# A change to a kernel

A Trainium2 kernel in Tile. Each change is traced through the code before it is run; then its result is given, and at the end why.

## The inputs

From the reference program:

~~~python
D_MODEL = 2048
BATCH = 1
SEQ = 256
DEPTH = 2
CHUNK = 64
Q_BLOCK = 128
EPS = 1e-6
ROPE_THETA = 10000.0
A_HEAD = 64
A_DIM = 3 * D_MODEL // 8
A_HEADS = A_DIM // A_HEAD
DECAY_LORA = max(32, int(round(1.8 * D_MODEL ** 0.5 / 32)) * 32)
AAA_LORA = max(32, int(round(1.8 * D_MODEL ** 0.5 / 32)) * 32)
GATE_LORA = max(32, int(round(0.6 * D_MODEL ** 0.8 / 32)) * 32)
RW_IN = 3 * A_DIM + DECAY_LORA + AAA_LORA + GATE_LORA
GN_EPS = 64e-5
B_QK = 64
B_V = 2 * B_QK
B_DIM = 3 * D_MODEL // 8
B_HEADS = B_DIM // B_V
B_IN = 2 * (B_HEADS * 2 * B_QK) + B_DIM
C_GROUP = 16
C_DIM = D_MODEL // 4
C_GROUPS = C_DIM // C_GROUP
C_STATE = 64
N_BRANCH = 3
N_IN = RW_IN + B_IN + C_DIM + N_BRANCH * D_MODEL
D_FF = ((8 * D_MODEL // 3) + 255) // 256 * 256
CONV_W = 3
kernel_name = 'hybrid_rwkv7_diffattn_s5_convglu_trunk'
~~~

The reference program's inputs, by name, type and shape:

~~~text
x: float32 [1, 256, 2048]
positions: int32 [1, 256]
norm_mix: float32 [2, 2048]
norm_ffn: float32 [2, 2048]
w_in: float32 [2, 2048, 11712]
b_gate: float32 [2, 6144]
rw_mix: float32 [2, 2752]
rw_w0: float32 [2, 768]
rw_w2: float32 [2, 96, 768]
rw_a0: float32 [2, 768]
rw_a2: float32 [2, 96, 768]
rw_g2: float32 [2, 256, 768]
rw_k_k: float32 [2, 768]
rw_k_a: float32 [2, 768]
rw_r_k: float32 [2, 12, 64]
rw_ln_w: float32 [2, 768]
rw_ln_b: float32 [2, 768]
da_lq1: float32 [2, 64]
da_lk1: float32 [2, 64]
da_lq2: float32 [2, 64]
da_lk2: float32 [2, 64]
da_subln: float32 [2, 128]
s5_lam_re: float32 [2, 32, 64]
s5_lam_im: float32 [2, 32, 64]
s5_log_dt: float32 [2, 32]
s5_b_re: float32 [2, 32, 64, 16]
s5_b_im: float32 [2, 32, 64, 16]
s5_c_re: float32 [2, 32, 16, 64]
s5_c_im: float32 [2, 32, 16, 64]
s5_d: float32 [2, 512]
s5_glu_w: float32 [2, 512, 512]
s5_glu_b: float32 [2, 512]
proj_a: float32 [2, 768, 2048]
proj_b: float32 [2, 768, 2048]
proj_c: float32 [2, 512, 2048]
w_out: float32 [2, 2048, 2048]
ffn_up: float32 [2, 2048, 11264]
ffn_conv: float32 [2, 3, 5632]
ffn_down: float32 [2, 5632, 2048]
norm_final: float32 [2048]
~~~

## The kernel

This version passes the check below. Parts that the changes do not touch are left out, as marked.

~~~python
import math
import numpy as np
import concourse.bass as bass
from concourse import mybir
F32 = mybir.dt.float32
F32R = mybir.dt.float32r
I32 = mybir.dt.int32
BF16 = mybir.dt.bfloat16
AF = mybir.ActivationFunctionType
ALU = mybir.AluOpType
AX = mybir.AxisListType
PSUM = bass.MemoryType.PSUM
# ... lines 13 to 31 left out
P_D, P_GB, P_NM, P_NF, P_SUB, P_CV2 = 58, 62, 66, 82, 98, 99
# ... lines 33 to 58 left out
    for _ in range(n - 1):
# ... lines 60 to 84 left out
class Trunk:
# ... lines 86 to 90 left out
        self.log, self.born, self.live = {}, {}, {}
# ... lines 92 to 97 left out
        self.roped = self.started = self.broken = False
# ... lines 99 to 130 left out
        for (key, sp), (_, write) in zip(spans, refs):
# ... lines 132 to 139 left out
    at = property(lambda self: self.t["A"])
# ... lines 141 to 150 left out
    def mm(self, out, lhsT, rhs, start, stop):
        n = self._n(rhs)
        dur = n / 2.4 + 2
        if rhs.dtype == F32:
            dur = max(53.0, n / 0.6 + 4)
            if rhs.shape[0] <= 64 and out.shape[0] <= 64:
                dur *= 0.5
            self.broken = True
        self.clock("P", dur, [out], [lhsT, rhs])
        self.nc.tensor.matmul(out, lhsT=lhsT, rhs=rhs, start=start, stop=stop, skip_group_check=True)
# ... lines 161 to 166 left out
    def tt(self, out, a, b, op, eng=None):
        if eng is None:
            self.clock("V", self.DVE_OP + 1.04 * self._n(out), [out], [a, b])
            self.nc.vector.tensor_tensor(out=out, in0=a, in1=b, op=op)
        else:
            self.clock("G", 140 + 2.2 * self._n(out), [out], [a, b])
            self.nc.gpsimd.tensor_tensor(out=out, in0=a, in1=b, op=op)
    def add(self, out, a, b, eng=None):
        self.tt(out, a, b, ALU.add, eng)
    def sub(self, out, a, b, eng=None):
        self.tt(out, a, b, ALU.subtract, eng)
    def mul(self, out, a, b, eng=None):
        self.tt(out, a, b, ALU.mult, eng)
# ... lines 180 to 183 left out
    def ts(self, out, a, s1, op0, s2=None, op1=None):
# ... lines 185 to 198 left out
    def scan(self, out, a, b):
        self.clock("V", self.DVE_OP + 1.04 * self._n(out), [out], [a, b])
        self.nc.vector.tensor_tensor_scan(out=out, data0=a, data1=b, initial=0.0, op0=ALU.mult, op1=ALU.add)
# ... lines 202 to 227 left out
    def tile(self, pool, shape, dt=F32, tag=None, bufs=None):
        if isinstance(pool, Carve):
            return pool.take(shape, dt)
        x = pool.tile(list(shape), dt, tag=tag, name=self.name(tag), bufs=bufs)
        live = self.live.setdefault((pool.name, tag), [])
        live.append(x.tensor.name)
        if len(live) > (bufs or 1):
            k = live.pop(0)
            self.born[live[-1]] = max([self.born.get(k, 0.0)] + [r[1] + self.HOP for r in self.log.pop(k, ())])
        return x
    def psum(self, tag, banks=1, bufs=1):
        return self.tile(self.pp, [128, 512 * banks], F32, tag, bufs)
# ... lines 240 to 242 left out
        for _ in range(3):
# ... lines 244 to 284 left out
    def hold(self, ns):
        t = self.pt + ns
        while self.pt < t:
            yield
    def hold_pool(self):
        t = self.t["G"] + self.HOP
        while self.pt < t:
            yield
# ... lines 293 to 320 left out
    def finish(self, g):
        self.flush()
        self.drain(g)
    def drain(self, g):
        while g in self.sides:
# ... lines 326 to 334 left out
    def gemm_tm(self, xh, xl, kt, cols, evac, end=None):
        tok = [slice(128 * t, 128 * t + 128) for t in range(2)]
# ... lines 337 to 407 left out
    pc = property(lambda self: self.prm[self.l][0])
# ... lines 409 to 418 left out
    def setup(self):
        nc, A = self.nc, self.A
        self.base = self.tc.alloc_tile_pool(name="base", bufs=1)
        self.pp = self.tc.alloc_tile_pool(name="psum", bufs=1, space=PSUM)
# ... lines 423 to 431 left out
        for _ in range(8):
# ... lines 433 to 504 left out
    def split_psum(self, hi, lo, ps, scale):
        self.copy(hi, ps, scale)
        self.stt(lo, ps, scale, hi.bitcast(F32), ALU.mult, ALU.subtract)
    def x_transpose(self, n, gain):
        XH, XL = self.XH, self.XL
        for h in range(2):
            ps = self.psum("s%d" % (2 * (n % 2) + h)).rearrange("p (q c) -> p q c", c=256)
# ... lines 512 to 519 left out
            for q in range(2):
                self.stt(XL[:, k + q, :], ps[:, q, :], gain[:, k + q:k + q + 1], XH.bitcast(F32)[:, k + q, :],
                         ALU.mult, ALU.subtract)
    def norm_end(self):
        ms = self.tile(self.base, [128, 2], tag="ms", bufs=2)
        tmp = self.tile(self.base, [128, 2], tag="mst", bufs=2)
        self.rs = self.tile(self.base, [128, 2], tag="rs", bufs=2)
# ... lines 527 to 529 left out
    def norm_bc(self):
        dg = self.tile(self.base, [128, 2, 128], tag="junk")
# ... lines 532 to 534 left out
        ps = self.psum("s0")
        self.mm(ps[:, 0:256], self.ones, dg.rearrange("p t c -> p (t c)"), True, True)
        self.RB = self.tile(self.base, [128, 256], tag="rb")
        self.copy(self.RB, ps[:, 0:256])
    def norm_tail(self):
        yield
        self.norm_end()
        yield from self.norm_bc()
    def last_chunk(self, gain):
        yield
        yield from self.x_transpose(NCH - 1, gain)
    def stage_end(self, n, gain):
        if n < NCH - 1:
            self.pend.append((self.side(self.x_transpose(n, gain)), 2 * n))
        else:
            self.pend.append((self.side(self.last_chunk(gain)), 2 * n))
            self.pend_norm = self.side(self.norm_tail())
    def due(self, kg):
        for g, d in self.pend:
            if d <= kg:
                self.finish(g)
        self.pend = [e for e in self.pend if e[1] > kg]
    def side(self, g):
        self.sides.append(g)
        return g
    def run_now(self, g):
        for _ in g:
            pass
    def ffn(self, l):
# ... lines 564 to 571 left out
        if not last:
            prg = self.params_side = self.side(self.params(l + 1))
            ahead = self.side(self.s5_ahead(l + 1, [self.tile(pool, [128, 1024], tag=t) for t in names[:-10:-1]]))
        def evac(n, ps):
            j, val = n // 2, n % 2
            rb = self.RB.unsqueeze(1).to_broadcast([128, 4, 256])
# ... lines 578 to 592 left out
            else:
# ... lines 594 to 597 left out
                for c, t in ((hi, "h"), (lo, "l")):
                    c.append(self.tile(pool, [128, 4, 256], F32R, tag=f"a{t}{j}"))
                self.copy(hi[j], cv)
                yield
                self.sub(lo[j], cv, hi[j].bitcast(F32))
# ... lines 603 to 605 left out
        if not last:
            self.finish(prg)
            gain = self.prm[l + 1][0][:, P_NM:P_NM + 16]
            self.norm_start()
        else:
            self.ssq = self.tile(self.base, [128, 2, NCH], tag="ssq", bufs=2)
        def final_gain(n):
            g = self.tile(self.base, [128, 512], tag="bg", bufs=2)
            self.dma("gpsimd", out=g, in_=self.A["norm_final"][512 * n:512 * n + 512].unsqueeze(0)
                     .to_broadcast([128, 512]))
            return g
        def evac_d(n, ps):
# ... lines 618 to 626 left out
            else:
# ... lines 628 to 630 left out
                if n == NCH - 2:
                    gain3.append(final_gain(n + 1))
# ... lines 633 to 637 left out
    def finale(self, t, ps, g):
        last = self.X[NCH - 1][:, t, :]
        self.add(last, ps[:, t, :], last)
        self.act(self.tile(self.base, [128, 512], tag="junk"), last, AF.Square, accum=self.ssq[:, t, NCH - 1:NCH])
        ms, tmp, rs = (self.tile(self.base, [128, 2], tag=n, bufs=2)[:, 0:1] for n in ("ms", "mst", "rs"))
# ... lines 643 to 655 left out
    def exp_to(self, out, x, pool, n):
# ... lines 657 to 659 left out
        self.ts(k, k, MAGIC, ALU.subtract)
# ... lines 661 to 663 left out
        yield "go"
        for f in (720, 120, 24, 6, 2, 1):
            self.stt(q, q, 1.0 / f, r, ALU.add, ALU.mult)
        yield "go"
        self.ts(r, k, 0.5, ALU.mult, MAGIC, ALU.add)
        self.ts(r, r, MAGIC, ALU.subtract)
        self.sub(k, k, r)
# ... lines 671 to 675 left out
    def reduce_angle(self, a, pool, n, big):
        def turns(k, x, unit):
            self.ts(k, x, 1.0 / unit, ALU.mult, MAGIC, ALU.add)
            self.ts(k, k, MAGIC, ALU.subtract)
        def take(x, k, c, src=None):
            self.stt(x, k, -c, x if src is None else src, ALU.mult, ALU.add)
        k = self.tile(pool, [128, n], tag="rak")
        if big:
# ... lines 684 to 689 left out
            yield "go"
# ... lines 691 to 694 left out
            yield "go"
# ... lines 696 to 704 left out
    def rope_tables(self):
        nc = self.nc
        pool = Carve(self.tile(self.base, [128, 1024], tag="th"))
# ... lines 708 to 715 left out
        yield from self.reduce_angle(ang.rearrange("p t c -> p (t c)"), pool, 64, True)
        yield
        self.cosr = self.tile(self.base, [128, 2, 32], tag="cosr")
        self.sinr = self.tile(self.base, [128, 2, 32], tag="sinr")
        self.cos_sin(self.cosr, self.sinr, ang)
        self.roped = True
    def s5_prepare(self, l, keep, pool, big, scratch):
        A = self.A
        T = lambda shape, tag: self.tile(pool, shape, F32, tag)
        flat = lambda shape, tag: self.tile(keep, shape, F32, tag)
        bt, ct = (flat([128, 1024], n).rearrange("p (x k c) -> p x k c", x=2, k=4) for n in ("bt", "ct"))
        ew = self.tile(self.base, [128, 3, 16], tag="er", bufs=2)
# ... lines 728 to 745 left out
        while not self.started:
            yield
        self.vcopy(pr[64:80, :].rearrange("p (a s) -> p a s", a=2),
                   ld[64:80, :].unsqueeze(2).to_broadcast([16, 2, 64]))
        yield
        ps = self.psum("s2")
# ... lines 752 to 758 left out
        yield from self.exp_to(dt, ldt, pool, 16)
        self.mul(t0, lr, dt)
        yield from self.exp_to(er, t0, pool, 16)
# ... lines 762 to 764 left out
        yield from self.reduce_angle(t0, pool, 16, True)
# ... lines 766 to 769 left out
        yield "go"
        yield from self.reduce_angle(ang.rearrange("p m j -> p (m j)"), pool, 128, False)
# ... lines 772 to 786 left out
        yield "go"
# ... lines 788 to 793 left out
        self.sub(t0, t0, t1)
        self.mul(fi, t0, den)
        yield
        b16 = lambda v: v.unsqueeze(2).to_broadcast([128, 16, 16])
        u0, u1 = T([128, 16, 16], "u0"), T([128, 16, 16], "u1")
        bn = big(0).rearrange("p (x j a c) -> p x j a c", x=2, j=16, a=2)
        bm = self.con[:, C_BM:C_BM + 2].unsqueeze(1).unsqueeze(3).to_broadcast([128, 16, 2, 16])
        for x, (p0, q0, p1, q1, op) in enumerate(((br, fr, bi, fi, ALU.subtract), (bi, fr, br, fi, ALU.add))):
            self.mul(u0, p0, b16(q0))
            self.mul(u1, p1, b16(q1))
            self.tt(u0, u0, u1, op)
            self.mul(bn[:, x], u0.unsqueeze(2).to_broadcast([128, 16, 2, 16]), bm)
            yield
        cn = big(1).rearrange("p (x k a s) -> p x k a s", x=2, k=4, a=2)
        cm = self.con[:, C_CM:C_CM + 2].unsqueeze(1).unsqueeze(3).to_broadcast([128, 4, 2, 64])
        for x, c in enumerate((cr, ci)):
            self.mul(cn[:, x], c.unsqueeze(2).to_broadcast([128, 4, 2, 64]), cm)
            yield "go"
        for x in range(2):
            ps = self.psum("s2")
# ... lines 814 to 817 left out
            self.copy(bt[:, x].rearrange("p k c -> p (k c)"), ps)
            ps = self.psum("s3")
# ... lines 820 to 822 left out
            self.copy(ct[:, x].rearrange("p k c -> p (k c)"), ps, -1.0 if x else 1.0)
        ec, es = big(0), big(1)
        c, d = (e.rearrange("p (j t) -> p j t", j=16) for e in (ec, es))
        self.gset(c[:, :, 0:1], 1.0)
        self.gset(d[:, :, 0:1], 0.0)
        for lv in range(6):
            m = 2 ** lv
            m1, m2 = (v[:, 0:16 * m].rearrange("p (j t) -> p j t", j=16) for v in scratch)
            pb = lambda w: w[:, lv, :].unsqueeze(2).to_broadcast([128, 16, m])
            c0, d0 = c[:, :, 0:m], d[:, :, 0:m]
            self.mul(m1, c0, pb(pwr))
            self.mul(m2, d0, pb(pwi))
            self.sub(c[:, :, m:2 * m], m1, m2)
            yield "go"
            self.mul(m1, c0, pb(pwi))
            self.mul(m2, d0, pb(pwr))
            self.add(d[:, :, m:2 * m], m1, m2)
            yield "go"
        return bt, ct, ec, es, ew
    def s5_ahead(self, l, tiles):
        while self.pend or self.pend_norm is not None:
            yield
        keep, pool = Carve(*tiles[0:2]), Carve(*tiles[2:6])
        bt, ct, ec, es, self.ew = yield from self.s5_prepare(
            l, keep, pool, lambda n: tiles[6 + n], [tiles[8][:, 512 * i:512 * i + 512] for i in range(2)])
        for i, v in enumerate((bt, ct)):
            self.dma("gpsimd", out=self.d_s5[i], in_=v.rearrange("p x k c -> p (x k c)"))
            self.dma("gpsimd", out=self.d_s5[2 + i], in_=(ec, es)[i])
        yield from self.hold_pool()
    def s5(self, l):
        alloc = lambda n: self.tc.alloc_tile_pool(name=f"{n}{l}", bufs=1, side="right", reuse_waits="tile")
        pool = keep = alloc("s5")
        T = lambda shape, tag, bufs=None: self.tile(pool, shape, F32, tag, bufs)
        big = lambda n: self.tile(self.base, [128, 1024], F32, f"x{n}")
        if l == 0:
            pool = alloc("s5p")
            bt, ct, ec, es, ew = yield from self.s5_prepare(
                l, keep, pool, big, [self.BE[:, 2 * i:2 * i + 2, :].rearrange("p a b -> p (a b)") for i in range(2)])
            pool.release()
        else:
            ew = self.ew
            bt, ct = (T([128, 1024], n).rearrange("p (x k c) -> p x k c", x=2, k=4) for n in ("bt", "ct"))
            ec, es = big(0), big(1)
            for i, v in enumerate((bt, ct)):
                self.dma("gpsimd", out=v.rearrange("p x k c -> p (x k c)"), in_=self.d_s5[i])
                self.dma("gpsimd", out=(ec, es)[i], in_=self.d_s5[2 + i])
            yield
        pool = alloc("s5m")
        decay = big(3)
        dv = decay.rearrange("p (j t) -> p j t", j=16)
        self.gset(dv[:, :, 0:1], 0.0)
        self.gcopy(dv[:, :, 1:64], ew[:, 0, :].unsqueeze(2).to_broadcast([128, 16, 63]))
        yield
        while "zc" not in self.done:
# ... lines 877 to 946 stand in the diff
                for i in range(2):
                    self.mul(ctmp[:, i], zj[:, :, :, 63], w(1 + i))
# ... lines 949 to 970 stand in the diff
        self.sub(self.ycl, yg, self.ych.bitcast(F32))
        self.done.add("yg")
    def za_evac(self, zt, db):
        rb = self.RB
        tiles = [("r", p) for p in range(6)] + [("k", p) for p in range(6)] + [("v", p) for p in range(6)]
        def evac(n, ps):
            parts = [(0, 4, 128)] if n < 4 else [(0, 2, 128)] if n == 4 else [(0, 2, 96), (2, 2, 128)]
            for m0, nm, w in parts:
                self.mul(zt[0:w, m0:m0 + nm, 1:257], ps[0:w, m0:m0 + nm, :],
                         rb[0:w].unsqueeze(1).to_broadcast([w, nm, 256]))
            yield
            vs = []
            for m0, nm, w in parts:
                for m in range(m0, m0 + nm):
                    if n < 5:
                        kind, p = tiles[4 * n + m]
                        c = P_MIX + 4 * n + m
                        dst = (self.RA[:, p, 1, :] if kind == "r" else self.K[:, p, :] if kind == "k"
                               else db[:, m, :])
                        if kind == "v":
                            vs.append((m, p))
                    else:
                        c = (P_ZW, P_ZA, P_ZG, P_ZG + 1)[m]
                        dst = (self.ZW[0:96], self.ZA[0:96], self.ZG[:, 0, :], self.ZG[:, 1, :])[m]
                    self.copy(db[0:w, m, :], zt[0:w, m, 0:256], self.pc[0:w, c:c + 1])
                    self.stt(dst, zt[0:w, m, 1:257], self.pm[0:w, c:c + 1], db[0:w, m, :], ALU.mult, ALU.add)
            for i in range(0, len(vs), 2):
                yield
                ps2 = self.psum("s0").rearrange("p (m t c) -> p m t c", m=2, t=2)
# ... lines 1000 to 1009 left out
    def rwkv(self, l):
        nc, A = self.nc, self.A
        RA, K, BE, VT = self.RA, self.K, self.BE, self.VT
        con, pc, ph = self.con, self.pc, self.ph
        bm = con[:, C_BM:C_BM + 2]
        while "za" not in self.done or "yg" not in self.done:
            yield
        pool = self.tc.alloc_tile_pool(name=f"ew{l}", bufs=1, reuse_waits="tile")
        T = lambda shape, tag, dt=F32, bufs=None: self.tile(pool, shape, dt, tag, bufs)
# ... lines 1019 to 1027 left out
        rs, rt = T([128, 2, 12], "rs12"), T([128, 2, 12], "rt12")
        ps = None
        for p0 in range(0, 6, 2):
            sq = [T([128, 256], "t%s" % i) for i in "wa"]
            for i in range(2):
                p = p0 + i
                self.act(sq[i], K[:, p, :], AF.Square, scale=pc[:, P_KK + p:P_KK + p + 1])
            yield
            ps = ps or self.psum("s1")
            for i in range(2):
                p = p0 + i
                for t in range(2):
                    self.mm(ps[:, 12 * t + 2 * p:12 * t + 2 * p + 2], sq[i][:, 128 * t:128 * t + 128], bm, True, True)
        yield
        self.ts(ss, ps[:, 0:24].rearrange("p (t h) -> p t h", t=2), 1e-24, ALU.max)
        self.rsqrt(rs, ss, rt)
# ... lines 1044 to 1046 left out
        def lora(p):
            cs = slice(128 * p, 128 * p + 128)
            ps = self.psum("s0")
            self.mm(ps[:, 0:256], w2[:, cs], self.ZW[0:96], True, True)
            self.mm(ps[:, 256:512], a2[:, cs], self.ZA[0:96], True, True)
            return ps
        yield from self.hold(3000)
        pl = lora(0)
        def spread(p):
            rx = T([128, 2, 128], "rx", bufs=2)
            self.vcopy(rx.rearrange("p t (h c) -> p t h c", h=2),
                       rs[:, :, 2 * p:2 * p + 2].unsqueeze(3).to_broadcast([128, 2, 2, 64]))
# ... lines 1059 to 1061 left out
        for p in range(6):
# ... lines 1063 to 1066 left out
            pb = self.psum("s1")
            for t in range(2):
                self.tr(pb[:, 128 * t:128 * t + 128], rx[:, t], t == 0)
            yield
            self.ts(L5[:, :, 1:65], v4(tw), -e5, ALU.mult, -e5, ALU.add)
            self.scan(C5.rearrange("p c t -> p (c t)"), con[:, C_RST:C_RST + 260],
# ... lines 1073 to 1075 left out
            self.stt(kn, K[:, p, :], pc[:, P_KK + p:P_KK + p + 1], pb[:, 0:256], ALU.mult, ALU.mult)
# ... lines 1077 to 1084 left out
            self.ts(ta, ta, -1.0, ALU.add, pc[:, P_KA + p:P_KA + p + 1], ALU.mult)
# ... lines 1086 to 1088 left out
            self.stt(pr, RA[:, p, 1, :], pc[:, P_RK + p:P_RK + p + 1], k2, ALU.mult, ALU.mult)
# ... lines 1090 to 1092 left out
            self.stt(v4(RA[:, p, 0, :]), v4(kn), -1.0, P5[:, :, 0:64], ALU.mult, ALU.mult)
            self.mul(BE[:, p, :], b1, IP)
            self.mul(K[:, p, :], k2, IP)
            self.mul(v4(RA[:, p, 1, :]), v4(RA[:, p, 1, :]), P5[:, :, 1:65])
            self.copy(self.PE[:, p, :], P5[:, :, 64])
            pb = self.psum("s1")
            for t in range(2):
                self.mm(pb[:, 2 * t:2 * t + 2], pr[:, 128 * t:128 * t + 128], bm, True, True)
            yield
            self.copy(self.BO[:, :, 2 * p:2 * p + 2], pb[:, 0:4].rearrange("p (t h) -> p t h", t=2))
# ... lines 1103 to 1105 left out
    def rwkv_inv(self, l):
        nc, con = self.nc, self.con
        RA, BE = self.RA, self.BE
        while "ew" not in self.done or "att" not in self.done:
            yield
        self.ttp = self.tc.alloc_tile_pool(name=f"tt{l}", bufs=1, reuse_waits="tile")
        self.yah, self.yal = (self.tile(self.ttp, [128, 6, 256], F32R, tag=t) for t in ("yah", "yal"))
        TT = self.TT = self.tile(self.ttp, [128, 24, 64], tag="tt")
        self.gset(TT, 0.0)
        pool = self.tc.alloc_tile_pool(name=f"inv{l}", bufs=1, reuse_waits="tile")
        T = lambda shape, tag, dt=F32, bufs=None: self.tile(pool, shape, dt, tag, bufs)
# ... lines 1117 to 1122 left out
        for p0, np_, b in ((0, 4, 0), (4, 2, 2)):
            pss = [self.psum("s%d" % b), self.psum("s%d" % (b + 1))]
            banks.append((p0, np_, pss))
            for p in range(p0, p0 + np_):
                for cp in range(2):
                    o = ((p - p0) * 2 + cp) * 64
                    for par in range(2):
                        t0 = 128 * cp + 64 * par
                        for h in range(2):
                            hs = slice(64 * h, 64 * h + 64)
                            self.mm(pss[h][64 * par:64 * par + 64, o:o + 64], BE[hs, p, t0:t0 + 64],
                                    RA[hs, p, 0, t0:t0 + 64], True, True)
        yield
        for p0, np_, pss in banks:
            for h in range(2):
                i0 = (h * 6 + p0) * 2
                self.mul(AT[:, i0:i0 + 2 * np_, :],
                         pss[h][:, 0:128 * np_].rearrange("p (i t) -> p i t", t=64),
                         strict.unsqueeze(1).to_broadcast([128, 2 * np_, 64]))
# ... lines 1142 to 1148 left out
        yield from self.hold(13000)
        for i in range(31):
            m, w = 31 - i, i + 1
            pv = PR[:, 0:m * w].rearrange("p (r c) -> p r c", c=w)
            self.mul(pv, LA[:, i, w:32].unsqueeze(2).to_broadcast([96, m, w]),
                     LT[:, i, 0:w].unsqueeze(1).to_broadcast([96, m, w]))
            self.add(LT[:, w:32, 0:w], LT[:, w:32, 0:w], pv)
            yield "go"
# ... lines 1157 to 1169 left out
        yield from self.hold(13000)
        W1 = T([128, 24, 32], "w1")
        for st in range(2):
            yield
            banks = []
            for i0, ni, b in ((0, 16, 0), (16, 8, 2)):
                pss = [self.psum("s%d" % b), self.psum("s%d" % (b + 1))]
                banks.append((i0, ni, pss))
                for i in range(ni):
                    for par in range(2):
                        a0, j = 64 * par, i0 + i
                        up, dn = slice(a0, a0 + 32), slice(a0 + 32, a0 + 64)
                        if st == 0:
                            self.mm(pss[par][dn, 32 * i:32 * i + 32], AT[up, j, 32:64], T11[up, j, :], True, True)
                        else:
                            self.mm(pss[par][up, 32 * i:32 * i + 32], W1[dn, j, :], TT[dn, j, 32:64], True, True)
            yield
            for i0, ni, pss in banks:
                for par in range(2):
                    a = slice(64 * par + 32 - 32 * st, 64 * par + 64 - 32 * st)
                    f = self.copy if par else self.vcopy
                    dst = TT[a, i0:i0 + ni, 32:64] if st else W1[a, i0:i0 + ni, :]
                    f(dst, pss[par][a, 0:32 * ni].rearrange("p (i t) -> p i t", t=32))
        pool.release()
        self.done.add("inv")
    def rwkv_state(self, l):
        nc, A, con, pc = self.nc, self.A, self.con, self.pc
        RA, BE, K, VT = self.RA, self.BE, self.K, self.VT
        while "inv" not in self.done:
            yield
        TT = self.TT
        pool = self.tc.alloc_tile_pool(name=f"st{l}", bufs=1, reuse_waits="tile")
        T = lambda shape, tag, dt=F32, bufs=None: self.tile(pool, shape, dt, tag, bufs)
# ... lines 1203 to 1205 left out
        self.dma("sync", out=lw, in_=A["rw_ln_w"][l].unsqueeze(0).to_broadcast([128, DA]))
# ... lines 1207 to 1209 left out
        idx = lambda h, p, cp: (h * 6 + p) * 2 + cp
        for cp in range(2):
            tc0 = 128 * cp
            BT, KTm = T([128, DA], "bt"), T([128, DA], "kt")
            todo = [(BT, BE, p) for p in range(6)] + [(KTm, K, p) for p in range(6)]
            pst = [self.psum("s%d" % i) for i in range(3)]
            for i, (_, src, p) in enumerate(todo):
                self.tr(pst[i // 4][:, 128 * (i % 4):128 * (i % 4) + 128], src[:, p, tc0:tc0 + 128], i % 4 == 0)
            yield
            for i, ps in enumerate(pst):
                for a, e in ((0, 4),) if i != 1 else ((0, 2), (2, 4)):
                    dst, _, p = todo[4 * i + a]
                    self.copy(dst[:, 128 * p:128 * (p + e - a)], ps[:, 128 * a:128 * e])
            if cp == 0:
                for p0 in range(0, 6, 2):
                    ps = self.psum("s3")
                    for i in range(2):
                        for kk in range(2):
                            self.mm(ps[:, 256 * i:256 * i + 256], g2[:, kk, 128 * (p0 + i):128 * (p0 + i) + 128],
# ... lines 1229 to 1232 left out
            m3 = con[:, C_MASK:C_MASK + 192].unsqueeze(1).to_broadcast([128, 2, 192])
            def scores(p0, b):
                pss = [self.psum("s%d" % b), self.psum("s%d" % (b + 1))]
                for p in (p0, p0 + 1):
                    o = 192 * (p - p0)
                    for par in range(2):
                        t0 = tc0 + 64 * par
                        ps_ = slice(64 * par, 64 * par + 64)
                        for h in range(2):
                            hs = slice(64 * h, 64 * h + 64)
                            self.mm(pss[h][ps_, o:o + 64], BE[hs, p, t0:t0 + 64], RA[hs, p, 1, t0:t0 + 64], True, True)
                        for h in range(2):
                            hs = slice(64 * h, 64 * h + 64)
                            self.mm(pss[h][ps_, o + 64:o + 192], K[hs, p, t0:t0 + 64], RA[hs, p, :, t0:t0 + 64], True, True)
# ... lines 1247 to 1259 left out
            hd = lambda h, p: slice(128 * p + 64 * h, 128 * p + 64 * h + 64)
# ... lines 1261 to 1263 left out
            half = [slice(0, 64), slice(64, 128)]
            pss = [self.psum("s2"), self.psum("s3")]
            for p in range(6):
                for h in range(2):
                    for q, ps in zip(half, pss):
                        self.mm(ps[half[h], 64 * p:64 * p + 64], SC[q, h, p, 64:128], VT[q, cp, hd(h, p)], True, True)
# ... lines 1270 to 1273 left out
            for par in range(2):
                c = 2 * cp + par
                t0 = 64 * c
                q, o_ = half[par], half[1 - par]
                if c:
                    pss = [self.psum("s0"), self.psum("s1")]
                    for p in range(6):
                        for x, qx in ((0, q), (1, o_)):
                            for h in range(2):
                                self.mm(pss[h][qx, 64 * p:64 * p + 64], RA[half[h], p, x, t0:t0 + 64], S0[half[h], p, :],
# ... lines 1284 to 1289 left out
                ps = self.psum("s2")
                for p in range(6):
                    for h in range(2):
                        self.mm(ps[half[h], 64 * p:64 * p + 64], TT[q, idx(h, p, cp), :], SR[q, h, p, :], True, True)
# ... lines 1294 to 1298 left out
                if c < 3:
                    ps = self.psum("s0")
                    for p in range(6):
                        o = [ps[half[h], 64 * p:64 * p + 64] for h in range(2)]
                        for h in range(2):
                            self.mm(o[h], BT[q, hd(h, p)], SA[q, h, p, :], True, False)
                        for h in range(2):
                            self.mm(o[h], KTm[q, hd(h, p)], VT[q, cp, hd(h, p)], False, True)
                psy = self.psum("s3")
                for p in range(6):
                    o = [psy[half[h], 64 * p:64 * p + 64] for h in range(2)]
                    for h in range(2):
                        self.mm(o[h], SC[q, h, p, 0:64], SA[q, h, p, :], True, False)
                    for h in range(2):
                        self.mm(o[h], SC[q, h, p, 128:192], VT[q, cp, hd(h, p)], False, True)
                yield
                if c < 3:
                    S1 = T([128, 6, 64], "s0", bufs=2)
                    pe = self.PE[:, :, c].unsqueeze(2).to_broadcast([128, 6, 64])
                    f = f64(ps, slice(0, 128))
# ... lines 1319 to 1330 left out
            b12 = lambda v: v.unsqueeze(2).to_broadcast([128, 12, 64])
# ... lines 1332 to 1335 left out
            yield "go"
            self.sub(y12, y12, b12(mu))
# ... lines 1338 to 1343 left out
            yield "go"
            self.mul(y12, y12, b12(mu))
            yield "go"
            self.mul(y12.rearrange("p a c -> p (a c)"), y12.rearrange("p a c -> p (a c)"), lw)
            yield "go"
            self.mul(sq, VT[:, cp, :].rearrange("p (a c) -> p a c", c=64), b12(self.BO[:, cp, :]))
            yield "go"
# ... lines 1351 to 1353 left out
            pss = [self.psum("s0"), self.psum("s1")]
# ... lines 1355 to 1359 left out
            for p in range(6):
                self.stt(ya[:, p, :], pss[p // 4][:, 128 * (p % 4):128 * (p % 4) + 128],
                         pc[:, P_LNB + p:P_LNB + p + 1], G[:, p, tc0:tc0 + 128], ALU.add, ALU.mult)
# ... lines 1363 to 1365 left out
            self.sub(self.yal[:, :, tc0:tc0 + 128], ya, self.yah.bitcast(F32)[:, :, tc0:tc0 + 128])
            yield "go"
# ... lines 1368 to 1375 left out
    def rope(self):
        while "zc" not in self.done or not self.roped:
            yield
        ZB = self.ZB
        r1, r2 = (self.tile(self.base, [128, 512], tag="bg", bufs=2)[:, 0:384].rearrange("p (g e) -> p g e", e=32)
                  for _ in range(2))
        for hf in range(2):
            while "zb%d" % (hf + 1) not in self.done:
                yield
            for t in range(2):
                v = ZB[:, t, 768 * hf:768 * hf + 768].rearrange("p (g h e) -> p g h e", h=2, e=32)
                x1, x2 = v[:, :, 0, :], v[:, :, 1, :]
                c = self.cosr[:, t, :].unsqueeze(1).to_broadcast([128, 12, 32])
                s = self.sinr[:, t, :].unsqueeze(1).to_broadcast([128, 12, 32])
                self.mul(r1, x1, s)
                self.mul(r2, x2, s)
                yield "go"
                self.mul(x1, x1, c)
                self.mul(x2, x2, c)
                yield "go"
                self.sub(x1, x1, r2)
                self.add(x2, x2, r1)
                yield "go"
        self.done.add("rope")
    def attention(self, l):
        nc, A, con = self.nc, self.A, self.con
        lam0 = 0.8 - 0.6 * math.exp(-0.3 * l)
        while not {"rope", "yg"} <= self.done:
            yield
        ZB = self.ZB
        pool = self.tc.alloc_tile_pool(name=f"at{l}", bufs=1, side="right", reuse_waits="tile")
        T = lambda shape, tag, dt=F32, bufs=None: self.tile(pool, shape, dt, tag, bufs)
        lq = T([128, 4, 64], "lq")
        for i, n in enumerate(("da_lq1", "da_lk1", "da_lq2", "da_lk2")):
            self.dma("gpsimd", out=lq[:, i, :], in_=A[n][l].unsqueeze(0).to_broadcast([128, 64]))
        sub_c = T([128, 1], "subc")
        self.ts(sub_c, self.pc[:, P_SUB:P_SUB + 1], 1.0 - lam0, ALU.mult)
# ... lines 1413 to 1417 left out
        yield from self.exp_to(ee, le, pool, 2)
        self.stt(lam, ee[:, 0:1], lam0, ee[:, 1:2], ALU.add, ALU.subtract)
        while "zb4" not in self.done:
# ... lines 1421 to 1424 left out
        def heads(n0, pl):
            B0, B1 = "s%d" % n0, "s%d" % (n0 + 1)
            V = lambda shape, tag: self.tile(pl, shape, F32, tag)
            while todo:
                h = todo.pop(0)
                ps = self.psum(B0).rearrange("p (b c) -> p b c", c=128)
# ... lines 1431 to 1438 left out
                pss = [self.psum(B0), self.psum(B1)]
                for i, o, n in spans:
                    for c in range(2):
                        cs = slice(64 * c, 64 * c + 64)
                        self.mm(pss[c][:, o:o + n], QK[cs, 0, 128 * i:128 * i + 128], QK[cs, 1, 0:n], i == 0, False)
                for c in range(2):
                    for i, o, n in spans:
                        self.mm(pss[c][:, o + n - 64:o + n], self.neg[:, 0:128], self.neg[:, 128:192], False, i == 1)
# ... lines 1447 to 1461 left out
                for i, o, n in spans:
                    self.copy(P[1][:, o:o + n], P[1][:, o:o + n], sm[:, 1, i:i + 1])
                    self.stt(P[0][:, o:o + n], P[0][:, o:o + n], sm[:, 0, i:i + 1], P[1][:, o:o + n],
                             ALU.mult, ALU.subtract)
                yield
                ps = self.psum(B0)
# ... lines 1468 to 1473 left out
                ps = self.psum(B1)
                vs = slice(1536 + 128 * h, 1536 + 128 * h + 128)
                self.mm(ps[:, 0:128], PT[:, 0:128], ZB[:, 0, vs], True, True)
                self.mm(ps[:, 128:256], PT[:, 128:256], ZB[:, 0, vs], True, False)
                self.mm(ps[:, 128:256], PT[:, 256:384], ZB[:, 1, vs], False, True)
# ... lines 1479 to 1483 left out
        mine = self.side(heads(2, pool))
        while "ew" not in self.done:
            yield
        if todo:
            pool2 = self.tc.alloc_tile_pool(name=f"au{l}", bufs=1, reuse_waits="tile")
            yield from heads(0, pool2)
            pool2.release()
        while mine in self.sides:
# ... lines 1492 to 1494 left out
        self.rsqrt(ro, so, T([128, 2, 6], "rt"))
        for t in range(2):
            v = ZB[:, t, 0:768].rearrange("p (h c) -> p h c", h=6)
            self.mul(v, v, ro[:, t, :].unsqueeze(2).to_broadcast([128, 6, 128]))
        yield
        for h0 in range(0, 6, 2):
            ps = self.psum("s%d" % (2 + h0 // 2 % 2))
            for h in (h0, h0 + 1):
                for t in range(2):
                    o = 256 * (h - h0) + 128 * t
                    self.tr(ps[:, o:o + 128], ZB[:, t, 128 * h:128 * h + 128], o == 0)
            yield
            f = lambda y: y[:, h0:h0 + 2, :].rearrange("p h t -> p (h t)")
            self.split_psum(f(self.ybh), f(self.ybl), ps, sub_c)
        yield
        pool.release()
        while "pc" not in self.done:
            yield
        self.zbp.release()
        self.done.add("att")
    def mix(self, l):
        A = self.A
        self.done = set()
        self.mixp = self.tc.alloc_tile_pool(name=f"mix{l}", bufs=1, reuse_waits="tile")
        M = lambda shape, tag, dt=F32, bufs=None: self.tile(self.mixp, shape, dt, tag, bufs)
        self.RA, self.K, self.BE = M([128, 6, 2, 256], "ra"), M([128, 6, 256], "k"), M([128, 6, 256], "be")
        self.VT, self.ZG = M([128, 2, DA], "vt"), M([128, 2, 256], "zg")
        self.PE = M([128, 6, 4], "pe")
        self.ybp = self.tc.alloc_tile_pool(name=f"yb{l}", bufs=1, side="right", reuse_waits="tile")
        self.ybh, self.ybl = (self.tile(self.ybp, [128, 6, 256], F32R, tag=t) for t in ("ybh", "ybl"))
        self.tile(self.ybp, [128, 8], tag="pad")
# ... lines 1526 to 1532 stand in the diff
        zt, db = self.tile(zap, [128, 4, 257], tag="zt"), self.tile(zap, [128, 4, 256], tag="db")
        self.gset(zt[:, :, 0:1], 0.0)
        self.l = l
        XH, XL = self.XH, self.XL
        xh, xl = (lambda k: XH[:, k, :]), (lambda k: XL[:, k, :])
        self.side(self.s5(l))
        def evac_c(n, ps):
            self.mul(self.u, ps, self.RB.unsqueeze(1).to_broadcast([128, 4, 256]))
            self.done.add("zc")
            yield
        self.gemm_cm(xh, xl, KT, [[128] * 4], evac_c)
        groups = [[128] * 4] * 4 + [[128] * 2, [96, 96, 128, 128]]
        self.pend.append((self.params_side, 7))
        if l == 0:
            self.side(self.rope_tables())
# ... lines 1548 to 1554 stand in the diff
        self.side(inv)
        self.side(self.rwkv_state(l))
        th, mg = {}, []
        MG, X = [None] * NCH, [None] * NCH
        xtag = lambda n: f"x{(n + 2) % NCH}"
        src = A["x"][0] if l == 0 else self.xs
        def merge(n):
            yield
            for h in range(2):
                ps = self.psum("s%d" % (2 * (n % 2) + h)).rearrange("p (q c) -> p q c", c=256)
                for q in range(2):
                    c0 = 128 * (2 * h + q)
                    for t in range(2):
                        self.tr(ps[:, q, 128 * t:128 * t + 128], MG[n][:, t, c0:c0 + 128], q + t == 0)
                yield
                k = slice(4 * n + 2 * h, 4 * n + 2 * h + 2)
                self.split_psum(mg[0][:, k, :], mg[1][:, k, :], ps, 0.5)
            X[n] = self.tile(self.base, [128, 2, 512], tag=xtag(n))
            self.load_x(X[n], n, src)
        thp = None
        def gate(br, n):
            bias = self.tile(self.base, [128, 512], tag="bg", bufs=2)
            c0 = D * br + 512 * n
            self.dma(
                "sync", out=bias, in_=A["b_gate"][l][c0:c0 + 512].unsqueeze(0).to_broadcast([128, 512]))
            def evac(_, ps):
                pool, tag = (thp, f"th{n}") if br == 0 and n else (self.base, "th" if br < 2 else xtag(n))
                h = th[n] = self.tile(pool, [128, 2, 512], tag=tag)
                for t in range(2):
                    self.stt(h[:, t, :], ps[:, t, :], self.rs[:, t:t + 1], bias, ALU.mult, ALU.add)
                yield
                self.act(h, h, AF.Tanh, scale=0.5)
            self.gemm_tm(xh, xl, KT, [512], evac)
        def proj(br, n, kt, yh, yl):
            def evac(_, ps):
                h = th[n]
                if br == 2:
                    MG[n] = h
                self.stt(h, h, 1.0, ps, ALU.add, ALU.mult)
                if br == 2:
                    return
                yield
                self.add(MG[n], MG[n], h)
# ... lines 1598 to 1603 stand in the diff
        def evac_g(n, ps):
            t = self.tile(self.base, [128, 4, 256], tag="th")
            for m in range(4):
                self.act(t[:, m, :], ps[:, m, :], AF.Tanh, scale=0.5, bias=self.ph[:, P_GB + m:P_GB + m + 1])
            yield
            self.stt(t, t, 1.0, self.u, ALU.add, ALU.mult)
            yield
            self.copy(ych, t, 0.5)
            yield
            self.stt(ycl, t, 0.5, ych.bitcast(F32), ALU.mult, ALU.subtract)
            self.done.add("yc")
        self.gemm_cm(lambda k: ych[:, k, :], lambda k: ycl[:, k, :], 4, [[128] * 4], evac_g)
        gate(2, 1)
        for n in range(NCH):
            if n > 1:
                gate(2, n)
            proj(2, n, 4, ych, ycl)
        self.flush()
        self.done.add("pc")
        for n in range(NCH):
            gate(1, n)
            if n == 0:
                self.until("att")
# ... lines 1627 to 1629 left out
        thp = self.tc.alloc_tile_pool(name=f"th{l}", bufs=1, side="right", reuse_waits="tile")
# ... lines 1631 to 1640 left out
        gain = self.pc[:, P_NF:P_NF + 16]
# ... lines 1642 to 1652 left out
    def until(self, flag):
        self.flush()
        while flag not in self.done:
            idle = True
            for g in list(self.sides):
                r = self.step(g)
                if r is False:
                    self.drop(g)
                idle = idle and r is None
            if idle:
                self.t["P"] += 200
    def weights(self):
        A, plan = self.A, []
        def put(src, rows, c0, w=512):
            for r in range(0, rows, 256):
                plan.append((src[r:r + 256, c0:c0 + w].rearrange("(k p) c -> p k c", p=128), w))
# ... lines 1669 to 1701 left out
    def run(self):
# ... lines 1703 to 1712 left out
        ps = self.psum("s3")
        self.tr(ps[:, 0:16], rows)
        gain = self.tile(self.base, [128, 16], tag="gain0")
# ... lines 1716 to 1718 left out
        def norm():
# ... lines 1720 to 1722 left out
            yield from self.norm_tail()
            self.started = True
        for n in range(1, NCH):
            self.pend.append((self.side(self.x_transpose(n, gain)), 2 * n))
        self.pend_norm = self.side(norm())
        self.params_side = self.side(self.params(0))
# ... lines 1729 to 1732 left out
        self.base.release()
# ... lines 1734 to 1742 left out
def kernel(**inputs):
    import concourse.bacc as bacc
    from concourse.bass_utils import run_bass_kernel_spmd
    from concourse.tile import TileContext
# ... lines 1747 to 1758 left out
~~~

## The check

Each version is built for the chip and then run in the instruction-level simulator with its race detector on. The run must end, and the outputs must be finite and agree with the reference within bounds. A version can fail by a data race, a semaphore race, a deadlock, NaN or inf, wrong values, a read of memory that it has not written, or a refusal by the build. The simulator fills memory that was never written with NaN and refuses most reads of bytes that still belong to an earlier tile. Tile gives a tile its slot at its first write; tiles of one tag take their slots in the order in which the code first writes them, while other ready work may be reordered; a deadlock over slots is found when the kernel is built.

## Change 1, to the kernel above

~~~diff
--- before.py
+++ after.py
@@ -877,70 +877,48 @@
             yield
         u = self.u
         yg = u
-        n2 = self.BE[:, 0:4, :].rearrange("p a b -> p (a b)")
-        rt, z2 = self.s5w
-        x2 = lambda v: v.rearrange("p (x t) -> p x t", x=2)
-        fq = lambda v: v.rearrange("p (x q t) -> p x q t", x=2, q=2)
+        zt = [T([128, 2048], "z"), self.s5w]
+        zs = [v.rearrange("p (c x t) -> p c x t", c=2, x=2) for v in zt]
+        rt = []
+        n2s = [self.BE[:, 0:4, :], self.RA[:, 0:4, 0, :]]
+        carry, ctmp = (self.BE[:, 4, 32 * i:32 * i + 32].rearrange("p (a x j) -> p a x j", a=2, x=2) for i in range(2))
         tok = lambda ck: slice(64 * ck, 64 * ck + 64)
-        zs = [None] * 8
-        carry = T([128, 2, 2, 8], "cy")
-        ctmp = T([128, 2, 2, 8], "cz")
-        def product(st):
-            h, ck = st % 2, st // 2
-            pb = [self.psum("s2"), self.psum("s3")]
+        def product(cp, h, kp):
+            pb = [self.psum("s2").rearrange("p (x c k t) -> p x c k t", x=2, c=2, k=2) for _ in range(1)]
+            pb.append(self.psum("s3").rearrange("p (x c k t) -> p x c k t", x=2, c=2, k=2))
             for x in range(2):
-                for k in range(4):
+                for k in range(2):
                     for q in range(2):
                         qs = slice(64 * h + 32 * q, 64 * h + 32 * q + 32)
-                        o = 256 * x + 64 * k
-                        self.mm(pb[q][:, o:o + 64], bt[qs, x, k, :], u[qs, k, tok(ck)], True, True)
-            return [x2(p) for p in pb]
-        def rot_in(st, pb):
-            h = st % 2
-            while st == 3 and not self.roped:
-                yield
-            z = zs[st] = (T([128, 1024], "z", 2) if st % 4 < 2 else z2 if st % 4 == 2 else
-                          self.tile(self.base, [128, 1024], F32, "th"))
+                        self.mm(pb[q][:, x, :, k, :], bt[qs, x, 2 * kp + k, :],
+                                u[qs, 2 * kp + k, 128 * cp:128 * cp + 128].rearrange("p (c t) -> p c t", c=2),
+                                True, True)
+            return [p.rearrange("p x c k t -> p (x c) (k t)") for p in pb]
+        def rot_in(h, kp, pb):
+            n2 = n2s[kp]
             for q in range(2):
-                o = 512 * h + 256 * q
-                for dst, e in ((z, ec), (n2, es)):
-                    self.mul(fq(dst)[:, :, q], pb[q], e[:, o:o + 256].unsqueeze(1).to_broadcast([128, 2, 256]))
+                o = 256 * q + 128 * kp
+                e = lambda v: v[:, 512 * h + o:512 * h + o + 128]
+                self.mul(zs[h][:, :, :, o:o + 128].rearrange("p c x t -> p x c t"),
+                         pb[q].rearrange("p (x c) t -> p x c t", x=2),
+                         e(ec).unsqueeze(1).unsqueeze(1).to_broadcast([128, 2, 2, 128]))
+                self.mul(n2[:, :, 128 * q:128 * q + 128], pb[q], e(es).unsqueeze(1).to_broadcast([128, 4, 128]))
                 yield "go"
-            self.add(z[:, 0:512], z[:, 0:512], n2[:, 512:1024], "g")
-            self.sub(z[:, 512:1024], z[:, 512:1024], n2[:, 0:512], "g")
-        def output(ck):
-            yp = self.psum("s1")
-            for k in range(4):
-                for x in range(2):
-                    for q in range(4):
-                        qs, o = slice(32 * q, 32 * q + 32), 512 * x + 256 * (q % 2) + 64 * k
-                        self.mm(yp[qs, 64 * k:64 * k + 64], ct[:, x, k, qs], zs[2 * ck + q // 2][:, o:o + 64],
-                                x == 0, x == 1)
-            return yp[:, 0:256].rearrange("p (k t) -> p k t", k=4)
-        pb = product(0)
-        yield
-        yield from rot_in(0, pb)
-        yield
-        pb = product(1)
-        yield from self.hold_pool()
-        for st in range(8):
-            h, ck = st % 2, st // 2
-            if st < 7:
-                yield from rot_in(st + 1, pb)
-                yield
-            if st < 6:
-                pb = product(st + 2)
-            if h == 0:
-                yp = output(ck - 1) if ck else None
-                uc = u[:, :, tok(ck)]
-                self.mul(uc, uc, self.pc[:, P_D:P_D + 4].unsqueeze(2).to_broadcast([128, 4, 64]), "g")
-            z = zs[st]
-            zj = z.rearrange("p (x j t) -> p x j t", x=2, j=8)
+            nv = n2.rearrange("p (x c) (q t) -> p x c q t", x=2, q=2)
+            for x, op in ((0, ALU.add), (1, ALU.subtract)):
+                v = zs[h][:, :, x, :].rearrange("p c (q t) -> p c q t", q=2)[:, :, :, 128 * kp:128 * kp + 128]
+                self.tt(v, v, nv[:, 1 - x], op, "g")
+        def scratch():
+            while not self.roped:
+                yield
+            rt.append(self.tile(self.base, [128, 1024], F32, "th").rearrange("p (x t) -> p x t", x=2))
+        def states(ck, h):
+            z = zs[h][:, ck % 2]
+            zj = z.rearrange("p x (j t) -> p x j t", j=8)
             if ck:
                 self.add(zj[:, :, :, 0], zj[:, :, :, 0], carry[:, h])
             for x in range(2):
-                zx = z[:, 512 * x:512 * x + 512]
-                self.scan(zx, decay[:, 512 * h:512 * h + 512], zx)
+                self.scan(z[:, x], decay[:, 512 * h:512 * h + 512], z[:, x])
                 yield "go"
             if ck < 3:
                 w = lambda i: ew[:, i, 8 * h:8 * h + 8].unsqueeze(1).to_broadcast([128, 2, 8])
@@ -949,22 +927,58 @@
                 self.sub(carry[:, h, 0], ctmp[:, 0, 0], ctmp[:, 1, 1])
                 self.add(carry[:, h, 1], ctmp[:, 0, 1], ctmp[:, 1, 0])
             e2 = lambda e: e[:, 512 * h:512 * h + 512].unsqueeze(1).to_broadcast([128, 2, 512])
-            self.mul(x2(rt), x2(z), e2(es))
+            r = rt[0]
+            self.mul(r, z, e2(es))
             yield "go"
-            self.mul(x2(z), x2(z), e2(ec))
+            self.mul(z, z, e2(ec))
             yield "go"
-            self.sub(z[:, 0:512], z[:, 0:512], rt[:, 512:1024])
-            self.add(z[:, 512:1024], z[:, 512:1024], rt[:, 0:512])
-            if h == 0 and yp is not None:
-                self.add(yg[:, :, tok(ck - 1)], yp, yg[:, :, tok(ck - 1)])
-            yield
-        yp = output(3)
-        yield
-        self.add(yg[:, :, tok(3)], yp, yg[:, :, tok(3)])
+            self.sub(z[:, 0], z[:, 0], r[:, 1])
+            self.add(z[:, 1], z[:, 1], r[:, 0])
+            yield "go"
+        def output(ck):
+            yp = self.psum("s1")
+            for k in range(4):
+                for x in range(2):
+                    for q in range(4):
+                        qs, o = slice(32 * q, 32 * q + 32), 256 * (q % 2) + 64 * k
+                        self.mm(yp[qs, 64 * k:64 * k + 64], ct[:, x, k, qs], zs[q // 2][:, ck % 2, x, o:o + 64],
+                                x == 0, x == 1)
+            return yp[:, 0:256].rearrange("p (k t) -> p k t", k=4)
+        def output_end(ck, yp):
+            self.add(yg[:, :, tok(ck)], yp, yg[:, :, tok(ck)])
+        pb = product(0, 0, 0)
+        yield
+        for cp in range(2):
+            for i in range(4):
+                yield from rot_in(i // 2, i % 2, pb)
+                yield
+                if i < 3:
+                    pb = product(cp, (i + 1) // 2, (i + 1) % 2)
+            uc = u[:, :, 128 * cp:128 * cp + 128]
+            self.mul(uc, uc, self.pc[:, P_D:P_D + 4].unsqueeze(2).to_broadcast([128, 4, 128]), "g")
+            yield from self.hold_pool()
+            if cp == 0:
+                yield from scratch()
+            for h in range(2):
+                yield from states(2 * cp, h)
+            yield
+            if cp == 0:
+                pb = product(1, 0, 0)
+            yp = output(2 * cp)
+            yield from states(2 * cp + 1, 0)
+            output_end(2 * cp, yp)
+            yield from states(2 * cp + 1, 1)
+            yield
+            yp = output(2 * cp + 1)
+            if cp == 0:
+                yield from self.hold(1500)
+            yield
+            output_end(2 * cp + 1, yp)
         self.act(yg, yg, AF.Gelu_apprx_tanh)
         pool.release()
         keep.release()
-        self.ych, self.ycl = (self.tile(self.zbp, [128, 4, 256], F32R, tag=t) for t in ("ych", "ycl"))
+        yc = self.tile(self.zbp, [128, 2, 4, 256], F32R, tag="yc")
+        self.ych, self.ycl = yc[:, 0], yc[:, 1]
         yield
         self.copy(self.ych, yg)
         yield
@@ -1526,7 +1540,7 @@
         self.zbp = self.tc.alloc_tile_pool(name=f"zb{l}", bufs=1, side="right", reuse_waits="tile")
         self.ZB = self.tile(self.zbp, [128, 2, B_IN], tag="zb")
         self.u = self.tile(self.zbp, [128, 4, 256], tag="u")
-        self.s5w = [self.tile(self.zbp, [128, 1024], tag=t) for t in ("ych", "ycl")]
+        self.s5w = self.tile(self.zbp, [128, 2048], tag="yc")
         self.lora = self.tc.alloc_tile_pool(name=f"lo{l}", bufs=1, reuse_waits="tile")
         self.ZW, self.ZA = (self.tile(self.lora, [128, 256], tag=t) for t in ("zw", "za"))
         zap = self.zap = self.tc.alloc_tile_pool(name=f"za{l}", bufs=1, reuse_waits="tile")
@@ -1548,7 +1562,7 @@
         self.gemm_cm(xh, xl, KT, groups, self.za_evac(zt, db))
         rw = self.rwkv(l)
         self.side(rw)
-        self.side(self.rope())
+        rope = self.side(self.rope())
         self.gemm_tm(xh, xl, KT, [512] * 4 + [256], self.zb_evac)
         self.side(self.attention(l))
         inv = self.rwkv_inv(l)
@@ -1598,6 +1612,7 @@
                 if br == 0:
                     self.pend.append((self.side(merge(n)), 2 * n))
             self.gemm_tm(lambda k: yh[:, k, :], lambda k: yl[:, k, :], kt, [512], evac)
+        self.finish(rope)
         gate(2, 0)
         self.until("yg")
         ych, ycl = self.ych, self.ycl
~~~

### Trace

1. The hunks, in order.
 - s5 setup: `zt` is `T([128, 2048], "z")` plus `self.s5w`. `n2s` is `BE[:, 0:4, :]` and `RA[:, 0:4, 0, :]`. `carry` and `ctmp` move into `BE[:, 4, 0:64]`.
 - `product`, `rot_in`: two chunks and two k per call, banks s2 and s3.
 - `scratch`, `states`: base tag "th" becomes the rotation scratch.
 - `output`, `output_end` and a new driver loop: bank s1.
 - `yc`: one F32R tile replaces tags "ych" and "ycl".
 - mix: `s5w` becomes one [128, 2048] tile with tag "yc".
 - mix: the rope generator is named, and `self.finish(rope)` is added before `gate(2, 0)`.

2. Product shapes. A bank of 512 floats splits as x=2, c=2, k=2, t=64. `pb[q][:, x, :, k, :]` is [128, 2, 64] with c step 128; the rhs `u[qs, 2 * kp + k, 128cp:128cp+128]` is [32, 2, 64]. The counts agree. lhsT is [32, 128] at partition 64h+32q, one of 0, 32, 64, 96. The two q row groups go to different banks (s2, s3), so different row tiles of one call never share a bank. Every matmul has start and stop set and writes its own columns. `first_mm` clears bits, not data, as the Trainium skill's PSUM page states, so eight writes to one bank stand together. The next call takes a new s2/s3 tile, whose first write waits for the readers of the old one.

3. Does the rotation use the right table columns? The passing code used offset 512h+256q, with 64k inside. Here o = 256q+128kp with 64k inside, k in 0..1, so global k is 2kp+k. For h=1, kp=1, q=1: o=384, table columns 896..1023, which are j=14, 15; the old layout gives 512+256+64·2=896. They agree. The destination `zs[h][:, :, :, o:o+128]` permuted to x, c, t is [128, 2, 2, 128]. `pb[q]` split back by x is the same, and e is broadcast to it. Three free dims already occur in the mul into `bn[:, x]`. Each mul has one PSUM input, the limit that the PSUM page gives for VectorE.

4. Is n2 complete before GpSimd reads it? For each kp, q=0 fills columns 0:128 and q=1 fills 128:256 of all four (x c) rows. `nv` is [128, x, c, q, 128]. `v` is zs split into c, q, 256 and cut at 128kp: [128, 2, 2, 128]. z0 adds nv[:, 1] and z1 subtracts nv[:, 0], the old signs. Both GpSimd operands are in SBUF, so that engine's ban on PSUM is kept. Every core reads only its own partitions.

5. Is RA half 0 free? za_evac writes `self.RA[:, p, 1, :]`, the other half. The first write of half 0 elsewhere is in rwkv, `v4(RA[:, p, 0, :])`, and rwkv waits for "yg". Nothing needs the half before that write. BE is first rewritten in rwkv too, and the layer 0 prepare scratch uses rows 0:4 in earlier program order. Row 4 columns 0:32 and 32:64 are disjoint from n2s[0]. The view (a x j) is 2·2·8=32, as the unchanged `ctmp[:, i]` mul needs: `zj[:, :, :, 63]` is [128, 2, 8]. Closed.

6. Driver by hand, cp=0: product(0,0,0), then i=0..3 cover (h,kp) = (0,0), (0,1), (1,0), (1,1). After each of the first three, the next product is issued from u columns 0:128. Only then does `self.mul(uc, uc, ...)` scale columns 0:128, so no product reads scaled u. `product(1, 0, 0)` reads columns 128:256, unscaled until the loop of cp=1 ends. `output_end(0)` and `output_end(1)` write columns 0:128 only. For cp=1 the loop starts with that pb, and after i=3 no product is left over. The scale of 128:256 precedes `output_end(2)`.

7. Is every z element written before the scan? For h=0, o takes 0, 128, 256, 384 with both c and x, filling all 2048 floats. states(0,0) and states(0,1) come after `scratch`. ck=0 skips the carry read. ck=0, 1, 2 write carry for each h, ck=1, 2, 3 read it. Between ck=1 and ck=2 zs is overwritten, but carry sits in BE row 4. ck=3 writes none. Closed.

8. Does cp=1 overwrite zs too early? `output(1)` reads `zs[q // 2][:, 1]` before rot_in of cp=1 in program order, so the write-after-read order is tracked. `output(0)` reads c=0 while states(1, ·) writes c=1, disjoint bytes. The output offset 256(q%2)+64k is the old 512x+256(q%2)+64k with x as its own dim.

9. Bank s1: output(0), its evacuation after states(1,0), then output(1), its evacuation. No second tile is taken before the first is read. In each column quadrant, x=0 starts and x=1 stops for one k before the next k clears that quadrant's bits. Finished sums keep their data. The other printed s1 users (rwkv and later) wait for "yg" directly or through "ew".

10. s2/s3 held from `product(1, 0, 0)` over states: could another writer get between in a cycle? za_evac uses s0; attention waits for "yg". Psum use inside params is left out. A waiting writer there would need the rot_in muls, but the printed lines show no other s2/s3 writer in that window, so they show no cycle.

11. Tag "th": rope_tables holds it in layer 0. `scratch` waits on `self.roped`, set after all its reads are issued. No sums are held in s2/s3 then, because i=3 issues no product. The next user, evac_g, follows `until("yg")`. One take per layer replaces two takes; r is overwritten for each state before `r[:, 1]` is read.

12. Tag "yc": 8192 bytes for both tiles. s5w's last reads are the matmuls of output(3), and yc's first write follows the Gelu in the data chain, so the slot frees first. `yc[:, 0]` is written by copy and `yc[:, 1]` by sub before matmuls use them; evac_g rewrites both. Space: z keeps 8192 bytes (2·1024 floats before), and cy and cz vanish. No growth.

13. `finish(rope)`: can it spin for ever? Rope needs "zc", `roped`, "zb1", "zb2". finish calls flush first, and the zb gemm is already issued. Rope does not depend on s5. The body of `drain` is left out, so whether it steps rope_tables is unseen, though by then the whole zb gemm has been issued. The effect is useful: r1 and r2 occupy both "bg" slots, and all their uses now precede the gate's bias tile.

14. Weighing. No step found a fault. The riskiest new access is n2 in `RA[:, 0:4, 0, :]`, closed by `while "za" not in self.done or "yg" not in self.done` before rwkv touches that half. What remains open is the unseen part of drain and params. The forecast is a pass.

Verdict before the run: it passes the check (chance of passing: 83 in 100).

### Result

The version passed the check.

## Why change 1 passed

A near version deadlocked:

~~~text
DeadlockException: Deadlock detected!
Tile bg439_3296 (needed by I-3297, InstDMACopy from kernel.py::150) is waiting for a slot of tag 'bg' of pool 'base' (bufs=2); all of that tag's slots are held by bg326_2463, bg327_2464.
If the tiles on a line above must be live at the same time, raise bufs= for their tag or give some of them another tag.
  line 1769, in kernel: with TileContext(nc) as tc:
~~~

From that version to this one:

~~~diff
--- before.py
+++ after.py
@@ -1563,5 +1563,5 @@
         rw = self.rwkv(l)
         self.side(rw)
-        self.side(self.rope())
+        rope = self.side(self.rope())
         self.gemm_tm(xh, xl, KT, [512] * 4 + [256], self.zb_evac)
         self.side(self.attention(l))
@@ -1613,4 +1613,5 @@
                     self.pend.append((self.side(merge(n)), 2 * n))
             self.gemm_tm(lambda k: yh[:, k, :], lambda k: yl[:, k, :], kt, [512], evac)
+        self.finish(rope)
         gate(2, 0)
         self.until("yg")
~~~

The place that could most easily break is tag "bg" of pool `base`, with `bufs=2`. `rope` takes both slots, `r1` and `r2`, once and reuses them for every half and token block. `gate` then takes a third tile of the tag, `bias`, written by `self.dma("sync", out=bias, ...)`.

The near version differs only by lacking `self.finish(rope)` and the name it needs. Its message says bg439_3296, needed by an InstDMACopy, waits while bg326_2463 and bg327_2464 hold every slot. These are likely `gate(2, 0)`'s `bias` and rope's `r1` and `r2`. Without the finish, rope's last `self.sub` and `self.add` could be emitted after that DMA, and while they had not run neither slot could be released. The rest of the cycle is not named; likely `gate`'s `stt`, which needs `bias`, stood ahead of the remaining rope work.

`self.finish(rope)` puts every rope access before `bias` in code order. The rule comes from the message: a tag's tiles need a free slot, and both were held. Before the change, the same unfinished-rope form passed; likely the old pacing of the s5 side let rope end before the gate, which no printed line shows.

The s5 rewrite holds for the reasons in the trace: unscaled `u` columns for `product(1, 0, 0)`, and `RA[:, 0:4, 0, :]` untouched until `rwkv` passes its "yg" wait.

On a chip. No chip run of this version is shown, and a pass in the simulator leaves that open.

The trace in hindsight. Step 13 decided it, with "all their uses now precede the gate's bias tile". It called this only "useful"; the near run shows the build deadlocks without it. Step 14 ranks n2 as "The riskiest new access", which the run does not refute, but its weighing leaves out "bg", the tag over which the near version deadlocked.

Step 9's "The other printed s1 users (rwkv and later) wait for "yg"" is incomplete: `x_transpose` takes s1 for even n with no such wait. Step 2's "eight writes to one bank" is false: a call of `product` writes four times to each bank, two x by two k, and eight times over s2 and s3 together; its conclusion stands. The other recounted sizes and offsets agree: 896, 2048 floats, 8192 bytes.

The pass settles steps 10 and 13, which rested partly on left-out params and `drain`.

To carry over. When a rewrite changes how interleaved generators are paced, check each shared tag all of whose slots one generator holds across its yields: if its last access can stand behind work that needs another stage's tile of that tag, emit that access before that tile is first written, raise `bufs=` or use another tag.
